# A change to a kernel

A Trainium2 kernel in raw Bass. Each change is traced through the code before it is run; then its result is given, and at the end why.

## The inputs

From the reference program:

~~~python
D_MODEL = 1024
BATCH = 1
SEQ = 512
DEPTH = 1
DEC_BATCH = 8
DEC_SEQ = 4
PAST_LEN = 1024
PAGE_SIZE = 128
NSA_HEADS = 16
NSA_GROUPS = 4
NSA_HPG = NSA_HEADS // NSA_GROUPS
NSA_DK = D_MODEL // NSA_HEADS
CMP_BLOCK = 32
CMP_STRIDE = 16
CMP_HID = 4 * NSA_DK
SEL_BLOCK = 64
N_SEL = 16
WINDOW = 512
FORCE_BONUS = 1e4
N_KV_SLOTS = 4
DIFF_HEADS = 8
DIFF_DD = D_MODEL // (2 * DIFF_HEADS)
DIFF_DV = 2 * DIFF_DD
D_FF = 4 * D_MODEL
NUM_BUCKETS = 32
MAX_DISTANCE = 128
Q_BLOCK = 128
EPS = 1e-6
NEG_INF = -1e30
TINY = 1e-30
SPLIT_SIZES = (NSA_HEADS * NSA_DK, 6 * NSA_GROUPS * NSA_DK, 3 * NSA_HEADS,
               2 * DIFF_HEADS * DIFF_DD, 2 * DIFF_HEADS * DIFF_DD, DIFF_HEADS * DIFF_DV,
               D_MODEL, D_MODEL)
SPLIT_POINTS = tuple(int(v) for v in np.cumsum(SPLIT_SIZES)[:-1])
N_IN = int(sum(SPLIT_SIZES))
kernel_name = "nsa_diffattn_gated_hybrid_step"
~~~

The reference program's inputs, by name, type and shape:

~~~text
x_prompt: float32 [1, 512, 1024]
x_sample: float32 [8, 4, 1024]
cache_nsa_kv: float32 [1, 80, 128, 4, 4, 64]
cache_diff_kv: float32 [1, 80, 128, 2, 8, 128]
cache_nsa_win: float32 [1, 8, 512, 2, 4, 64]
page_table: int32 [8, 8]
rel_bias_table: float32 [32, 24]
attn_norm: float32 [1, 1024]
w_in: float32 [1, 1024, 7728]
nsa_q_gain: float32 [1, 64]
nsa_k_gain: float32 [1, 64]
cmp_pe_k: float32 [1, 32, 64]
cmp_w1_k: float32 [1, 2048, 256]
cmp_w2_k: float32 [1, 256, 64]
cmp_pe_v: float32 [1, 32, 64]
cmp_w1_v: float32 [1, 2048, 256]
cmp_w2_v: float32 [1, 256, 64]
diff_q_gain: float32 [1, 64]
diff_k_gain: float32 [1, 64]
lambda_q1: float32 [1, 64]
lambda_k1: float32 [1, 64]
lambda_q2: float32 [1, 64]
lambda_k2: float32 [1, 64]
diff_subln: float32 [1, 128]
w_o: float32 [1, 1024, 1024]
mlp_norm: float32 [1, 1024]
w_up: float32 [1, 1024, 4096]
w_down: float32 [1, 4096, 1024]
~~~

## The kernel

This version passes the check below. Parts that the changes do not touch are left out, as marked.

~~~python
import math
from contextlib import ExitStack
import numpy as np
import concourse.bass as bass
from concourse import mybir
from concourse.alu_op_type import AluOpType as ALU
F32 = mybir.dt.float32
F32R = mybir.dt.float32r
I32 = mybir.dt.int32
ACT = mybir.ActivationFunctionType
AX = mybir.AxisListType
P = 128
D_MODEL = 1024
SEQ = 512
DEC_B, DEC_T = 8, 4
# ... lines 16 to 19 left out
N_PAGES = PAST // PAGE
HEADS, GROUPS, DK = 16, 4, 64
HPG = HEADS // GROUPS
KVW = GROUPS * DK
CMP_BLOCK, CMP_STRIDE, CMP_HID = 32, 16, 256
# ... lines 25 to 27 left out
DHEADS, DD, DV = 8, 64, 128
D_FF = 4 * D_MODEL
# ... lines 30 to 32 left out
TINY = 1e-30
# ... lines 34 to 36 left out
QT = SEQ // P
TT = QT + 1
CW = 512
BROW = 1556
BTOP = PAST + DEC_T - 1
STRIP = 912
DECW = 1040
class Chain:
    def __init__(self, eng, sem, base=0):
        self.eng, self.sem, self.base, self.n = eng, sem, base, 0
# ... lines 47 to 50 left out
class Space:
# ... lines 52 to 54 left out
    def sb(self, name, shape, dt=F32):
        return self.ctx.enter_context(self.nc.sbuf_tensor(f"{self.stage}_{name}", shape, dt))
    def ctx_sb(self, ctx, name, shape, dt=F32):
        return ctx.enter_context(self.nc.sbuf_tensor(f"{self.stage}_{name}", shape, dt))
    def ps(self, name, shape):
        return self.ctx.enter_context(self.nc.psum_tensor(f"{self.stage}_{name}", shape, F32))
    def sem(self, name):
        self.sems.append(self.nc.alloc_semaphore(f"{self.stage}_{name}"))
        return self.sems[-1]
# ... lines 64 to 71 left out
        self.ident = s.sb("ident", [P, P])
# ... lines 73 to 86 left out
        self.first = s.ctx_sb(ctx, "first", [P, 2 * KT * CW])
# ... lines 88 to 103 left out
        self.win = s.ctx_sb(ctx, "win", [P, 2, WINDOW // P, 2 * KVW])
# ... lines 105 to 121 left out
        rows = slice(ROWS * b, ROWS * (b + 1))
# ... lines 123 to 132 left out
    tok = slice(2 * DEC_T * i + SEQ, 2 * DEC_T * (i + 1) + SEQ)
# ... lines 134 to 145 left out
def win_load(sp, d, g, i):
    for k in range(WINDOW // P):
        for b in range(2):
            sp.dma_start(g.ahead.win[:, b, k, :], d["cache_win"][2 * i + b, P * k:P * (k + 1), :]).then_inc(g.win_in[k], 16)
# ... lines 150 to 162 left out
    rows = d["cache_nsa"].rearrange("n t (h e) -> (n t h) e", h=2)
# ... lines 164 to 169 left out
    return bass.AP(tensor=ap.tensor, offset=ap.offset, ap=[[0, n]] + [list(x) for x in ap.ap][-1:])
# ... lines 171 to 181 left out
NC = len(CHUNKS)
# ... lines 183 to 186 left out
    return bass.AP(tensor=t.tensor, offset=t.offset, ap=[[BROW, HEADS + DHEADS], [1, BROW]])
def bias_strips(d, first, n):
    t = d["kc_s"]
    return bass.AP(tensor=t.tensor, offset=t.offset + first * BROW + BTOP - 384, ap=[[BROW, n], [-1, P], [1, STRIP]])
# ... lines 191 to 198 left out
        ident = shared.ident
# ... lines 200 to 237 left out
        rows = lambda t: P if t < QT else N_DEC
# ... lines 239 to 614 left out
CHP = SEQ // CMP_STRIDE
JP = CMP_STRIDE // 2
# ... lines 617 to 619 left out
def compress(nc, d, shared):
    with ExitStack() as ctx:
# ... lines 622 to 634 left out
        ident, gain = shared.ident, shared.k_gain
# ... lines 636 to 645 left out
        turned, x_hi, x_lo = s.sem("turned"), s.sem("x_hi"), s.sem("x_lo")
# ... lines 647 to 703 left out
        def _(act):
# ... lines 705 to 714 left out
            def gelu(n):
                if n >= 2:
                    act.wait_ge(row_mm, n - 1)
                for ht in range(2):
                    act.wait_ge(hid_mm, 2 * n + ht + 1)
                    nc.scalar.activation(hid[:, n % 2, ht, :], ph[:, 2 * (n % 2) + ht, :], ACT.Gelu_apprx_tanh,
                                         bias=pe_h[:, 2 * (n % 2) + ht:2 * (n % 2) + ht + 1]).then_inc(hid_ready, 1)
# ... lines 722 to 749 left out
        def _(dve):
# ... lines 751 to 769 left out
            def lay_out(v):
                n, jh = divmod(v, 2)
                pair, k = divmod(n, 2)
# ... lines 773 to 777 left out
                src = raw[pair % 2].rearrange("p (b s) e -> p b s e", b=4)
# ... lines 779 to 793 left out
            def low_parts(v):
                if v >= 2:
                    dve.wait_ge(*half_read(v - 2))
                for s2 in range(2):
                    js = slice(2 * s2, 2 * s2 + 2)
                    dve.wait_ge(x_hi, 2 * v + s2 + 1)
                    nc.vector.tensor_tensor(xl[:, v % 2, js, :, 0:P], laid[v % 2][:, js, :, :],
                                            xh[:, v % 2, js, :, 0:P].bitcast(F32), ALU.subtract).then_inc(x_lo, 1)
            def rows(n):
# ... lines 803 to 806 left out
                if k:
                    nc.vector.tensor_copy(out[0:r, 1, :], pc[0:r, 1, 0:KVW]).then_inc(out_ready, 1)
                    return
                dve.wait_ge(squared, n // 2 + 1)
                nc.vector.tensor_reduce(stat[0:r, 0, :], sq[0:r, :].rearrange("p (g e) -> p g e", e=DK),
                                        AX.X, ALU.add).then_inc(summed, 1)
# ... lines 813 to 835 left out
            for k in range(2):
                dve.wait_ge(x_hi, LAID + k + 1)
                nc.vector.tensor_tensor(xpl[k][:, :, 0:P], laid_p[k], xph[k][:, :, 0:P].bitcast(F32), ALU.subtract).then_inc(x_lo, 1)
            rows(N_UNITS - 1)
            for k in range(2):
                dve.wait_ge(turned, k + 1)
# ... lines 842 to 847 left out
        def _(pe):
# ... lines 849 to 879 left out
            for v in range(HALVES):
# ... lines 881 to 890 left out
                for j in range(4):
                    jp = 4 * jh + j
                    for ht in range(2):
                        col = slice(P * ht, P * (ht + 1))
                        o = ph[:, 2 * (n % 2) + ht, :].rearrange("p (g c) -> p g c", g=GROUPS)
                        for half in range(2):
# ... lines 897 to 899 left out
                            first, last = jp == 0 and half == 0, jp == JP - 1 and half == 1
# ... lines 901 to 928 left out
            def hidden_turned(k):
# ... lines 930 to 932 left out
                ins.then_inc(turned, 1)
# ... lines 934 to 939 left out
CHP = SEQ // CMP_STRIDE
HEADS_AT_ONCE = 4
LAM_INIT = 0.8 - 0.6 * math.exp(-0.3 * 0)
def lambda_steps(nc, dve, act_exp_done, lam, lv, step, ready):
# ... lines 944 to 946 left out
    nc.vector.tensor_reduce(lam[:, 1:3], lv[:, 0:2, :], AX.X, ALU.add).then_inc(ready, 1)
# ... lines 948 to 950 left out
def load_head(sp, d, g, h, u):
    tok = lambda ap: ap.rearrange("(t p) c -> p t c", p=P)
    cols = lambda slot: bass.ds(h * P + slot * 1024, P)
    dq, dk, dv, dstrip = head_places(g)
    for dst, src in ((dq[:, u, :, :], tok(d["qd"][0:SEQ, cols(0)])), (dk[:, u, :, :], tok(d["diff_p"][:, cols(0)])),
                     (dv[:, u, :, :], tok(d["diff_p"][:, cols(1)])),
                     (dstrip[:, u, :], d["toep"][bass.ds(h + HEADS, 1), :, 0:SEQ].rearrange("h p x -> (h p) x"))):
        sp.dma_start(dst, src).then_inc(g.h_in[u], 16)
# ... lines 959 to 963 left out
def prompt_attention(nc, d, shared):
    with ExitStack() as ctx:
        s = Space(nc, ctx, "pa")
        q = s.sb("q", [P, 2, QT, HPG * DK])
        ks = s.sb("ks", [P, 2, QT, 2, DK])
        kw = s.sb("kw", [P, 2, QT, 2, DK])
# ... lines 970 to 976 stand in the diff
        q_t = s.sb("q_t", [P, 2, SEQ])
        keys = s.sb("keys", [P, 4, SEQ])
# ... lines 979 to 992 stand in the diff
        merge = s.sb("merge", [P, 2, QT, HPG * DK])
        osq = merge[:, 0, :, :].rearrange("p t (h e) -> p (t h) e", e=DV)
        ident = shared.ident
        lam, lv, gain = shared.ahead.lam, shared.lv, shared.gain
        ps_s = s.ps("ps_s", [P, 4, CW])
        ps_t = s.ps("ps_t", [P, 2, CW])
        ps_o = s.ps("ps_o", [P, 2, CW])
        begun, begun_pe = s.sem("begun"), s.sem("begun_pe")
        g_in = [s.sem(f"g_in{u}") for u in range(2)]
# ... lines 1002 to 1008 stand in the diff
        pool_step = s.sem("pool_step")
# ... lines 1010 to 1018 stand in the diff
            def __init__(self, n):
                h, t = divmod(n, QT)
                self.n, self.h, self.t, self.u, self.width, self.tile = n, h, t, h % HEADS_AT_ONCE, P * (t + 1), n
                self.opens_tile, self.closes_tile = True, True
                self.needs = [("q", h, 0), ("k", h, 0)] if t == 0 else []
                self.lhs = [q_t[x, h % 2, P * t:P * (t + 1)] for x in HALF]
                self.rhs = [keys[x, h % 2, 0:self.width] for x in HALF]
                self.bias = [dstrip[:, self.u, P * (QT - 1 - t):SEQ]] * 2
                self.clamp = 3e38
                self.sums = [rsum[:, n % 8, x, 0:1] for x in range(2)]
                self.values = [dv[:, self.u, k, :] for k in range(t + 1)]
                self.turns = [("p", n, 0)]
# ... lines 1031 to 1067 stand in the diff
        for h in range(1, DHEADS):
            FILL[QT * h - 2] = [("q", h, 0), ("k", h, 0)]
        for g in range(GROUPS):
# ... lines 1071 to 1077 stand in the diff
            for n in (j - LAG, j - LAG + 1):
                if 0 <= n < N:
                    TURN_ORDER += UNITS[n].turns
        TURN = {x: r for r, x in enumerate(TURN_ORDER)}
# ... lines 1082 to 1104 stand in the diff
        @block.sync
        def _(sp):
            def tok(ap):
                return ap.rearrange("(t p) c -> p t c", p=P)
# ... lines 1109 to 1122 stand in the diff
                    sp.dma_start(merge[:, k, :, :], tok(d[name][0:SEQ, HPG * DK * g:HPG * DK * (g + 1)])).then_inc(merge_in, 16)
            load_group(0, 0)
            load_group(1, 1)
            for h in range(HEADS_AT_ONCE, DHEADS):
                sp.wait_ge(combined, QT * (h - HEADS_AT_ONCE + 1))
                load_head(sp, d, shared, h, h % HEADS_AT_ONCE)
            constant_loads(sp, d, shared)
            pair_rows(sp, d, shared, 0)
# ... lines 1131 to 1137 stand in the diff
            load_merge(0)
            for g in range(GROUPS):
                if g + 2 < GROUPS:
                    sp.wait_ge(combined, NH + 2 * QT * (g + 1))
                    load_group(g + 2, g % 2)
                for hp in range(2):
                    sp.wait_ge(merged, 2 * QT * g + QT * (hp + 1))
                    at = HPG * DK * g + P * hp
                    sp.dma_start(tok(d["oa"][0:SEQ, at:at + P]), oa[:, g % 2, :, P * hp:P * (hp + 1)]).then_inc(oa_out[g % 2], 16)
                if g + 1 < GROUPS:
                    load_merge(g + 1)
            for u in range(2):
                sp.wait_ge(oa_out[u], 32 * (GROUPS // 2))
        @block.gpsimd
        def _(pool):
            pool.wait_ge(combined, NH)
            step = Chain(pool, pool_step)
            for t in range(QT):
                for h in range(0, DHEADS, 2):
                    two = slice(h, h + 2)
# ... lines 1158 to 1168 left out
            for g in range(GROUPS):
                two = slice(2 * g, 2 * g + 2)
# ... lines 1171 to 1177 left out
                for hp in range(2):
                    for t in range(QT):
                        mine = oa[:, g % 2, t, P * hp:P * (hp + 1)]
                        pool.wait_ge(combined, NH + 2 * QT * g + QT * hp + t + 1)
                        step(nc.gpsimd.tensor_tensor(mine, mine, merge[:, 0, t, P * hp:P * (hp + 1)], ALU.mult))
                        nc.gpsimd.tensor_tensor(mine, mine, ob[:, t, 2 * g + hp, :], ALU.add).then_inc(merged, 1)
        @block.tensor
        def _(pe):
            def stand():
                pe.sem_inc(begun_pe, 1)
            def place(x):
                r = TURN[x]
# ... lines 1190 to 1197 stand in the diff
                        stand()
                    src = [(dq if kind == "q" else dk)[:, h % HEADS_AT_ONCE, t, :] for t in range(QT)]
                else:
                    g, u = h - DHEADS, (h - DHEADS) % 2
                    if kind == "q" and half == 0:
                        pe.wait_ge(g_in[u], 16 * G_LOADS * (g // 2 + 1))
                        stand()
                    if kind == "q":
                        src = [q[:, u, t, P * half:P * (half + 1)] for t in range(QT)]
                    elif kind == "k":
                        src = [(ks, kw)[half][:, u, t, :, :].rearrange("p a e -> p (a e)") for t in range(QT)]
                    else:
                        src = [kc[:, u, :, :].rearrange("p a e -> p (a e)")]
                bank = place(x)
# ... lines 1212 to 1214 left out
                ins.then_inc(turned, 1)
            def scores(x):
                for need in x.needs:
                    pe.wait_ge(copied[copier[TURN[need]]], copies[TURN[need]])
# ... lines 1219 to 1224 left out
            def turn(x):
                for a, entry in enumerate(x.turns):
                    if x.n < NH:
# ... lines 1228 to 1230 left out
                    stand()
                    bank = place(entry)
                    for k, v in enumerate(x.values):
                        r = v.shape[0]
# ... lines 1235 to 1250 stand in the diff
            def values(x):
                if x.opens_tile and x.tile >= 2:
                    pe.wait_ge(combined, x.tile - 1)
                    stand()
                for a, entry in enumerate(x.turns):
                    pe.wait_ge(copied[copier[TURN[entry]]], copies[TURN[entry]])
# ... lines 1257 to 1282 stand in the diff
                for a in range(2):
                    act.wait_ge(scored, 2 * x.n + a + 1)
                    tile = sc[:, x.n % 6, a, 0:x.width]
                    nc.scalar.activation(tile, tile, ACT.Exp, scale=-1.0, bias=nmax[:, x.n % 6, a:a + 1],
                                         accum_out=x.sums[a]).then_inc(probs, 1)
# ... lines 1288 to 1299 stand in the diff
                act.wait_ge(turned, r + 1)
                if x.n >= NH:
                    act.wait_ge(*free_level(x))
                elif x.free_level > 0:
# ... lines 1304 to 1336 stand in the diff
                step(nc.vector.tensor_scalar(gain[:], gain[:], 1.0 - LAM_INIT, None, ALU.mult))
                step(nc.vector.memset(maps[:], 1.0))
                step(nc.vector.tensor_copy(maps[:, 1:2], lam[:, 0:1]))
            def score(x):
                dve.wait_ge(scores_mm, x.n + 1)
                if x.n >= 6:
                    dve.wait_ge(turned, TURN[UNITS[x.n - 6].turns[-1]] + 1)
                dve.sem_inc(begun, 1)
# ... lines 1345 to 1348 left out
            def fill_copy(x):
                r = TURN[x]
                dve.wait_ge(turned, r + 1)
                out = place_of(x)
                nc.vector.tensor_copy(out, ps_t[:, r % 2, 0:out.shape[1]]).then_inc(copied["dve"], 1)
            def copy(x):
                r = TURN[x.turns[1]]
                dve.wait_ge(turned, r + 1)
                dve.wait_ge(*free_level(x))
                rows, w = x.values[0].shape[0], P * len(x.values)
                nc.vector.tensor_copy(x.p_t[1][0:rows, 0:w], ps_t[0:rows, r % 2, 0:w]).then_inc(copied["dve"], 1)
            def mix_maps(n):
                dve.wait_ge(probs, 2 * n + 4)
                two = slice(n % 8, n % 8 + 2)
# ... lines 1363 to 1367 left out
                for x in UNITS[n:n + 2]:
                    both = sc[:, x.n % 6, :, 0:x.width]
                    nc.vector.scalar_tensor_tensor(out=both[:, 0, :], in0=both[:, 1, :], scalar=mix[:, x.n % 8, 2:3],
                                                   in1=both[:, 0, :], op0=ALU.mult, op1=ALU.add).then_inc(mixed, 1)
            def combine_head(x):
                dve.wait_ge(valued, x.n + 1)
# ... lines 1374 to 1395 stand in the diff
                    if 0 <= n < NH - 2:
                        combine_head(UNITS[n])
                if j < N:
                    score(UNITS[j])
# ... lines 1400 to 1407 stand in the diff
                    combine_head(UNITS[NH - 2])
                if j < N:
                    score(UNITS[j + 1])
                if j == 0:
                    lambdas()
                if NH <= j - LAG + 1 < N:
                    copy(UNITS[j - LAG + 1])
                if j - LAG == NH:
                    combine_head(UNITS[NH - 1])
# ... lines 1417 to 1426 stand in the diff
ROWS = P // 2
NCOL = PAST + DEC_T
CMPS = ROWS
C_GROUP, C_STACK, C_IDX, C_WIN, C_MAP, C_NSA, C_DIFF = 0, 128, 192, 209, 213, 215, 343
# ... lines 1431 to 1446 left out
        half, dh = (r // 32) % 2, (r % 32) // DEC_T
# ... lines 1448 to 1450 left out
def select_weights():
    c0 = np.arange(CMPS)[:, None] * CMP_STRIDE
    s0 = np.arange(N_SLC)[None, :] * SEL_BLOCK
    shared = np.clip(np.minimum(c0 + CMP_BLOCK, s0 + SEL_BLOCK) - np.maximum(c0, s0), 0, None)
# ... lines 1455 to 1458 left out
KEYS_FIRST = 2
def decode_steps():
    out = []
    for i in range(PAIRS):
# ... lines 1463 to 1470 left out
        first = KEYS_FIRST if i + 1 < PAIRS else N_PAGES
        out += key_steps(0, first) + [(i, *x) for x in VALUE_STEPS] + key_steps(first, N_PAGES)
    return out + [(PAIRS - 1, *x) for x in DIFF_STEPS]
def decode_attention(nc, d, shared):
    with ExitStack() as ctx:
        s = Space(nc, ctx, "de")
        sel = shared.big[:].rearrange("p b (k e) -> p b k e", k=N_PAGES)
        ahead = shared.ahead
        win, dk, qn, qd, kc = ahead.win, ahead.dk, ahead.qn, ahead.qd, ahead.kc
# ... lines 1480 to 1487 left out
        vc = s.sb("vc", [P, KVW])
        gates = s.sb("gates", [P, 3])
# ... lines 1490 to 1504 left out
        part = s.sb("part", [P, CW])
        o_n = s.sb("o_n", [P, DK])
        o_d = s.sb("o_d", [P, DV])
        table, ident = shared.table, shared.ident
        ps_t = s.ps("ps_t", [P, 4, CW])
# ... lines 1510 to 1513 left out
        begun, begun_pe = s.sem("begun"), s.sem("begun_pe")
# ... lines 1515 to 1520 left out
        turned, few_mm, few_read, scores_mm, scored = (
            s.sem(n) for n in ("turned", "few_mm", "few_read", "scores_mm", "scored"))
        copied = {"act": s.sem("copied_act"), "dve": s.sem("copied_dve")}
# ... lines 1524 to 1531 left out
        STEPS = decode_steps()
        N = len(STEPS)
        AT = {x: g for g, x in enumerate(STEPS)}
        SEL0, SEL1, WIN0, DIF0, DIF1 = range(5)
        NG = 5
        LAST = [("sel", 3, 0), ("sel", 7, 0), ("win", 3, 0), ("dif", 3, 3), ("dif", 7, 3)]
        GROUP_OF = {}
        for x, (kind, a, b) in enumerate((("sel", 0, 4), ("sel", 4, 8), ("win", 0, 4), ("dif", 0, 4), ("dif", 4, 8))):
# ... lines 1540 to 1543 left out
        pairs = range(PAIRS)
# ... lines 1545 to 1547 left out
        FEW_A = {AT[i, "win_n", 0, 0] + 3: i for i in pairs}
        FEW_B = {AT[i, "dif_n", 0, 3] + 3: i for i in pairs}
        after = lambda table, n: {g + n: i for g, i in table.items()}
        EXP_CMP, GROUP_AT, PG_STEP, SHARE_AT, IMP_STEP = (after(FEW_A, n) for n in (1, 3, 5, 6, 8))
# ... lines 1552 to 1591 left out
        def _(sp):
            def load_new(i):
                new = slice(2 * DEC_T * i, 2 * DEC_T * (i + 1))
                split = lambda ap: ap.rearrange("(b t) e -> t b e", b=2)
                sp.dma_start(sel_n, split(d["nsa_s"][new, 2 * KVW:4 * KVW])).then_inc(new_in, 16)
# ... lines 1597 to 1599 left out
            def load_new_v(i):
                sp.dma_start(vc[:], d["vc_s"][P * i:P * (i + 1), :]).then_inc(new_v_in, 16)
# ... lines 1602 to 1611 left out
            def load_v(pages, i, k):
                if i:
                    sp.wait_ge(dv_read, N_PAGES * (i - 1) + k + 1)
                for b in range(2):
                    sp.dma_start(dv[:, b, k, :], d["cache_diff"][bass.ds(pages[b][k], 1), :, 1024:2048]
                                 .rearrange("n p e -> (n p) e")).then_inc(dv_in[k], 16)
            def load_k(pages, i, k):
                n = N_PAGES * i + k - KEY_PAGES
                if n >= 0:
# ... lines 1621 to 1626 stand in the diff
            for i in range(PAIRS - 1):
                if i:
                    shared.pages.append(page_values(sp, d, shared, i + 1))
                pages, following = shared.pages[i:i + 2]
                sp.wait_ge(q_turned, i + 1)
                sp.wait_ge(turned, AT[i, "cmp", 0, 0] + 1)
# ... lines 1633 to 1682 left out
        def _(pe):
            def stand():
                pe.sem_inc(begun_pe, 1)
            def turn(g):
                i, kind, k, m = STEPS[g]
                bank = ps_t[:, g % 4, :]
                if kind in ("sel", "win"):
                    src, arrived = (sel, sel_in) if kind == "sel" else (win, win_in)
# ... lines 1691 to 1695 left out
                elif kind in ("sel_n", "win_n", "dif_n"):
                    src = {"sel_n": sel_n, "win_n": win_n, "dif_n": dk_n}[kind]
# ... lines 1698 to 1718 left out
                elif kind == "p_sel" or kind == "p_win":
# ... lines 1720 to 1722 left out
                    for x in range(4):
                        cols = slice(P * (4 * k + x), P * (4 * k + x + 1))
# ... lines 1725 to 1738 left out
                ins.then_inc(turned, 1)
            def multiply(g):
                i, kind, k, m = STEPS[g]
                tile = slot[:, g % 4, :]
                pe.wait_ge(copied[owner[g]], level[g])
                ins = None
                if kind in ("sel", "win", "sel_n", "win_n", "cmp", "dif", "dif_n"):
                    bank, at = score_place(i, kind, k)
# ... lines 1747 to 1764 left out
                    for x in range(2):
                        for b in range(2):
                            lhs = qdb[:, i % 2, m + 4 * x, b, :] if kind in ("dif", "dif_n") else qb[:, x, b, :]
# ... lines 1768 to 1886 left out
        def _(dve):
            step = Chain(dve, step_sem)
            def stand():
                dve.sem_inc(begun, 1)
# ... lines 1891 to 1901 left out
            def read(i, x):
                n = NG * i + x
                dve.wait_ge(scores_mm, n + 1)
                bank = ps_s[:, n % 2, :]
                if x in (SEL0, SEL1):
                    cols = slice(CW * x, CW * (x + 1))
# ... lines 1908 to 1912 left out
                else:
                    k = x - DIF0
                    cols = slice(CW * k, CW * (k + 1))
# ... lines 1916 to 2042 left out
HALF = D_FF // 2
FT = HALF // P
WS = 2048
PAIR = TOKENS // 2
def finish(nc, d, shared):
    with ExitStack() as ctx:
# ... lines 2049 to 2063 left out
        more = [w[N_DEC * k:N_DEC * (k + 1), 1, :].rearrange("p (j c) -> p j c", j=4) for k in range(2)]
# ... lines 2065 to 2068 left out
        ident = shared.ident
# ... lines 2070 to 2080 left out
        merged, normed_out, turned, t_hi, t_lo = (s.sem(n) for n in ("merged", "normed", "turned", "t_hi", "t_lo"))
# ... lines 2082 to 2089 left out
        rows = lambda t: P if t < QT else N_DEC
        NU = HALF // 256
# ... lines 2092 to 2100 left out
        TURNS = [(what, t, k) for what, t in (("o", 0), ("o", 1), ("o", 2), ("o", 3), ("h", 0), ("o", 4), ("h", 1), ("h", 2),
                                              ("h", 3), ("h", 4)) for k in range(2)]
        TURN = {x: r for r, x in enumerate(TURNS)}
# ... lines 2104 to 2113 left out
        Y_PARTS = (slice(0, CW), slice(CW, D_MODEL - P))
# ... lines 2115 to 2517 left out
        shared = Shared(nc, ctx)
# ... lines 2519 to 2573 left out
~~~

## The check

Each version is built for the chip and then run in the instruction-level simulator with its race detector on. The run must end, and the outputs must be finite and agree with the reference within bounds. A version can fail by a data race, a semaphore race, a deadlock, NaN or inf, wrong values, a read of memory that it has not written, or a refusal by the build. The simulator fills memory that was never written with NaN and refuses most reads of bytes that still belong to an earlier tile.

## Change 1, to the kernel above

~~~diff
--- before.py
+++ after.py
@@ -970,7 +970,16 @@
         kc = s.sb("kc", [CHP, 2, 2, DK])
         vs = s.sb("vs", [P, 2, QT, DK])
         vw = s.sb("vw", [P, 2, QT, DK])
-        vc = s.sb("vc", [CHP, 2, DK])
+        lent, at = shared.ahead.win[:].rearrange("p b k e -> p (b k e)"), 0
+        borrowed = []
+        for size in (2 * SEQ, HPG * P, HPG * P, 2 * KVW, QT * KVW, 2 * P):
+            borrowed.append(lent[:, at:at + size])
+            at += size
+        q_more = borrowed[0].rearrange("p (h c) -> p h c", h=2)
+        cmp_p, cmp_t = borrowed[1], borrowed[2]
+        v_blocks = borrowed[3].rearrange("p (u c) -> p u c", u=2)
+        cmp_o = borrowed[4].rearrange("p (t h e) -> p t h e", t=QT, h=HPG)
+        o_t = borrowed[5].rearrange("p (h c) -> p h c", h=2)
         strip = s.sb("strip", [P, 2, HPG, STRIP])
         gates = s.sb("gates", [P, 2, QT, HPG * 3])
         dq, dk, dv, dstrip = head_places(shared)
@@ -979,14 +988,14 @@
         kc_t = s.sb("kc_t", [P, 2, CHP])
         sc = s.sb("sc", [P, 6, 2, SEQ])
         p_t = s.sb("p_t", [P, 2, 2, SEQ])
-        pc_t = s.sb("pc_t", [CHP, 2, P])
-        o_t = s.sb("o_t", [P, 2, P])
         nmax = s.sb("nmax", [P, 6, 2])
         rsum = s.sb("rsum", [P, 8, 2, 3])
         maps = s.sb("maps", [P, 2])
-        coef = s.sb("coef", [P, 4, 6])
+        coef = s.sb("coef", [P, 4, 4])
+        cmp_max = s.sb("cmp_max", [P, QT * HPG])
+        cmp_coef = s.sb("cmp_coef", [P, QT * HPG])
         mix = s.sb("mix", [P, 8, 3])
-        part = s.sb("part", [P, 6 * DK])
+        part = s.sb("part", [P, 2, 2, DK])
         oa = s.sb("oa", [P, 2, QT, HPG * DK])
         ob = s.sb("ob", [P, QT, DHEADS, DV])
         ssum = s.sb("ssum", [P, QT * DHEADS])
@@ -1002,7 +1011,8 @@
         h_in = shared.h_in
         scores_mm, scored, probs, mixed, turned, valued = (
             s.sem(n) for n in ("scores_mm", "scored", "probs", "mixed", "turned", "valued"))
-        cmp_done, wide_done, wide_copied = s.sem("cmp_done"), s.sem("wide_done"), s.sem("wide_copied")
+        wide_done, wide_copied = s.sem("wide_done"), s.sem("wide_copied")
+        blocks_zeroed, cmp_ready, cmp_probs = s.sem("blocks_zeroed"), s.sem("cmp_ready"), s.sem("cmp_probs")
         copied = {"act": s.sem("copied_act"), "dve": s.sem("copied_dve")}
         combined, step_sem, lam_dot, lam_exp = s.sem("combined"), s.sem("dve_step"), s.sem("lam_dot"), s.sem("lam_exp")
         oa_out = [s.sem(f"oa_out{u}") for u in range(2)]
@@ -1010,9 +1020,9 @@
         o_sq, o_root, ob_scale = s.sem("o_sq"), s.sem("o_root"), s.sem("ob_scale")
         merge_in, merged = s.sem("merge_in"), s.sem("merged")
         block = ctx.enter_context(nc.Block())
-        NH, NG = DHEADS * QT, 2 * QT * 3
+        NH, NG = DHEADS * QT, 2 * QT * 2
         N = NH + GROUPS * NG
-        G_LOADS, H_LOADS = 12, 4
+        G_LOADS, H_LOADS = 11 + HPG, 4
         HALF = [slice(DK * x, DK * (x + 1)) for x in range(2)]
         first_of = lambda g: NH + NG * g
         class Head:
@@ -1031,37 +1041,32 @@
                 self.p_t = [p_t[:, n % 4 // 2, n % 2, :]]
                 self.out = [ps_o[:, n % 2, 0:DV]]
                 self.free_level = n - 3
+        def q_place(g, hp):
+            return q_t[:, hp, :] if g % 2 else q_more[:, hp, :]
         class Branch:
             def __init__(self, n):
                 g, r = divmod(n - NH, NG)
-                m, br = divmod(r, 3)
+                m, br = divmod(r, 2)
                 hp, t = divmod(m, QT)
                 self.n, self.g, self.hp, self.t, self.br, self.u = n, g, hp, t, br, g % 2
                 self.m, self.tile = 2 * QT * g + m, NH + 2 * QT * g + m
-                self.opens_tile, self.closes_tile = br == 0, br == 2
+                self.opens_tile, self.closes_tile = br == 0, br == 1
                 self.needs = [("q", DHEADS + g, hp)] if r % (NG // 2) == 0 else []
                 if r == 0:
-                    self.needs += [("k", DHEADS + g, 0), ("k", DHEADS + g, 1), ("c", DHEADS + g, 0)]
-                n_keys, first, at = P * (t + 1), P * (QT - 1 - t), 2 * (1 - g % 2)
-                two = [strip[:, self.u, 2 * hp + x, :] for x in range(2)]
-                self.lhs = [q_t[x, hp, P * t:P * (t + 1)] for x in HALF]
-                if br == 0:
-                    c0 = first + CMP_BLOCK - 1
-                    self.width, self.rhs, self.values = CHP, [kc_t[x, self.u, :] for x in HALF], [vc[:, self.u, :]]
-                    self.bias = [x[:, c0:c0 + CMP_STRIDE * (CHP - 1) + 1:CMP_STRIDE] for x in two]
-                else:
-                    v = (vs, vw)[br - 1]
-                    self.width, self.rhs = n_keys, [keys[x, at + br - 1, 0:n_keys] for x in HALF]
-                    self.values = [v[:, self.u, k, :] for k in range(t + 1)]
-                    self.bias = [x[:, first:SEQ] for x in two]
-                self.clamp = 3e38 if br else 1e29
+                    self.needs += [("k", DHEADS + g, 0), ("k", DHEADS + g, 1)]
+                first, at = P * (QT - 1 - t), 2 * (1 - g % 2)
+                v = (vs, vw)[br]
+                self.lhs = [q_place(g, hp)[x, P * t:P * (t + 1)] for x in HALF]
+                self.width = P * (t + 1)
+                self.rhs = [keys[x, at + br, 0:self.width] for x in HALF]
+                self.values = [v[:, self.u, k, :] for k in range(t + 1)]
+                self.bias = [strip[:, self.u, 2 * hp + x, first:SEQ] for x in range(2)]
+                self.clamp = 3e38
                 self.sums = [rsum[:, self.m % 8, x, br:br + 1] for x in range(2)]
                 self.turns = [("p", n, x) for x in range(2)]
-                self.turn_no = self.tile - NH
-                self.p_t = [pc_t[:, x, :] if br == 0 else p_t[:, br - 1, x, :] for x in range(2)]
-                self.out = [ps_o[:, self.tile % 2, 3 * DK * x:3 * DK * x + DK] for x in range(2)]
-                wide = ps_o[:, self.tile % 2, 0:6 * DK].rearrange("p (h c) -> p h c", h=2)[:, :, DK:3 * DK]
-                self.wide, self.wide_part = wide, wide[HALF[max(br, 1) - 1], :, :]
+                self.p_t = [p_t[:, br, x, :] for x in range(2)]
+                self.wide = ps_o[:, self.tile % 2, 0:2 * P].rearrange("p (h c) -> p h c", h=2)
+                self.wide_part = self.wide[HALF[br], :, :]
         UNITS = [Head(n) if n < NH else Branch(n) for n in range(N)]
         LAG = 4
         FILL = {}
@@ -1071,7 +1076,11 @@
             b, x = first_of(g), DHEADS + g
             FILL[b - 4] = [("q", x, 0), ("k", x, 0)]
             FILL[b - 2] = [("k", x, 1), ("c", x, 0)]
-            FILL[b + 2] = [("q", x, 1)]
+            FILL[b] = [("q", x, 1)]
+            FILL[b + 2] = [("cs", x, 0)]
+            FILL[b + 6] = [("cp", x, 0)]
+            FILL[b + 8] = [("co", x, 0), ("co", x, 1)]
+        EXP_CMP, SUM_CMP = ({first_of(g) + n: g for g in range(GROUPS)} for n in (4, 6))
         TURN_ORDER = [("q", 0, 0), ("k", 0, 0)]
         for j in range(0, N + LAG, 2):
             TURN_ORDER += FILL.get(j, [])
@@ -1082,23 +1091,21 @@
         def copier_of(x):
             kind, h, half = x
             early = kind in ("k", "c") and 0 < h <= DHEADS
-            return "act" if kind == "q" or early or (kind == "p" and half == 0) else "dve"
+            return "act" if kind in ("q", "cp") or early or (kind == "p" and half == 0) else "dve"
         copier = [copier_of(x) for x in TURN_ORDER]
         copies = [copier[:r + 1].count(copier[r]) for r in range(len(TURN_ORDER))]
         VALUES_AFTER = {n: [n - 2] for n in range(2, NH)}
         VALUES_AFTER[NH - 1] = [NH - 3, NH - 2]
         VALUES_AFTER[NH] = [NH - 1]
         assert sorted(sum(VALUES_AFTER.values(), [])) == list(range(NH))
-        CLOSED_AFTER = {x.n + 1: x for x in UNITS[NH:] if x.closes_tile}
-        TURNED_BACK_AFTER = {x.n + (3 if x.n + 1 < N else 2): x for x in UNITS[NH:] if x.closes_tile}
         def free_level(x):
-            if x.br == 0:
-                return cmp_done, x.turn_no
-            return (wide_done, x.turn_no) if x.turn_no else (valued, NH)
+            return (wide_done, x.m) if x.m else (valued, NH)
         def place_of(x):
             kind, h, half = x
             if kind == "q":
-                return q_t[:, h % 2 if h < DHEADS else half, :]
+                return q_t[:, h % 2, :] if h < DHEADS else q_place(h - DHEADS, half)
+            if kind == "cp":
+                return cmp_t
             if kind == "k":
                 return keys[:, h % 2 if h < DHEADS else 2 * (1 - (h - DHEADS) % 2) + half, :]
             return kc_t[:, (h - DHEADS) % 2, :]
@@ -1109,14 +1116,17 @@
             def load_group(g, u):
                 q_cols, cols = bass.ds(g * HPG * DK, HPG * DK), lambda slot: bass.ds(g * DK + slot * KVW, DK)
                 pairs = [(q[:, u, :, :], tok(d["q"][0:SEQ, q_cols])), (vs[:, u, :, :], tok(d["nsa_p"][:, cols(3)])),
-                         (vw[:, u, :, :], tok(d["win_p"][:, cols(1)])), (vc[:, u, :], d["vc_p"][:, cols(0)]),
+                         (vw[:, u, :, :], tok(d["win_p"][:, cols(1)])),
                          (strip[:, u, :, :], d["toep"][bass.ds(g * HPG, HPG), :, :].rearrange("h p x -> p h x")),
                          (gates[:, u, :, :], tok(d["g"][0:SEQ, bass.ds(g * HPG * 3, HPG * 3)]))]
                 for k in range(2):
                     pairs += [(ks[:, u, :, k, :], tok(d["nsa_p"][:, cols(2)])), (kw[:, u, :, k, :], tok(d["win_p"][:, cols(0)])),
                               (kc[:, u, k, :], d["kc_p"][:, cols(0)])]
+                pairs += [(v_blocks[CHP * h:CHP * (h + 1), u, DK * h:DK * (h + 1)], d["vc_p"][:, cols(0)]) for h in range(HPG)]
                 assert len(pairs) == G_LOADS
-                for dst, src in pairs:
+                for n, (dst, src) in enumerate(pairs):
+                    if g == 0 and n == len(pairs) - HPG:
+                        sp.wait_ge(blocks_zeroed, 1)
                     sp.dma_start(dst, src).then_inc(g_in[u], 16)
             def load_merge(g):
                 for k, name in enumerate(("ga", "gb")):
@@ -1131,7 +1141,6 @@
             shared.pages = [page_values(sp, d, shared, i) for i in range(2)]
             sp.wait_ge(combined, NH)
             sel_load(sp, d, shared, shared.pages[0], range(N_PAGES))
-            win_load(sp, d, shared, 0)
             for k in range(KEYS_AHEAD):
                 key_load(sp, d, shared, shared.pages[0], 0, k)
             sp.wait_ge(o_sq, 1)
@@ -1190,8 +1199,44 @@
                 if r >= 2:
                     pe.wait_ge(copied[copier[r - 2]], copies[r - 2])
                 return ps_t[:, r % 2, :]
+            def of(entry):
+                return copied[copier[TURN[entry]]], copies[TURN[entry]]
+            def compressed(x):
+                kind, h, half = x
+                g, u = h - DHEADS, (h - DHEADS) % 2
+                if kind == "cs":
+                    pe.wait_ge(*of(("q", h, 0)))
+                    stand()
+                    pe.wait_ge(*of(("q", h, 1)))
+                    stand()
+                    pe.wait_ge(*of(("c", h, 0)))
+                elif kind == "cp":
+                    pe.wait_ge(cmp_probs, g + 1)
+                else:
+                    pe.wait_ge(*of(("cp", h, 0)))
+                stand()
+                bank = place(x)
+                if kind == "cs":
+                    for r in range(QT):
+                        t = QT - 1 - r
+                        for head in range(HPG):
+                            rows = HALF[head % 2]
+                            at = P * r + CHP * head
+                            ins = pe.matmul(bank[:, at:at + CHP], q_place(g, head // 2)[rows, P * t:P * (t + 1)], kc_t[rows, u, :],
+                                            start=True, stop=True)
+                elif kind == "cp":
+                    for r in range(QT):
+                        ins = pe.transpose(bank[:, P * r:P * (r + 1)], cmp_p[:, P * r:P * (r + 1)], ident[:])
+                else:
+                    for r in range(2):
+                        at = P * (2 * half + r)
+                        ins = pe.matmul(bank[:, KVW * r:KVW * (r + 1)], cmp_t[:, at:at + P], v_blocks[:, u, :], start=True, stop=True)
+                ins.then_inc(turned, 1)
             def fill(x):
                 kind, h, half = x
+                if kind in ("cs", "cp", "co"):
+                    compressed(x)
+                    return
                 if h < DHEADS:
                     if kind == "q":
                         pe.wait_ge(h_in[h % HEADS_AT_ONCE], 16 * H_LOADS * (h // HEADS_AT_ONCE + 1))
@@ -1235,16 +1280,20 @@
                         ins = pe.transpose(bank[0:r, P * k:P * (k + 1)], sc[:, x.n % 6, a, P * k:P * k + r], ident[:])
                     ins.then_inc(turned, 1)
             def wide_values(x):
+                pe.wait_ge(combined, x.tile - 1)
+                stand()
                 for unit in (UNITS[x.n - 1], x):
                     for entry in unit.turns:
-                        pe.wait_ge(copied[copier[TURN[entry]]], copies[TURN[entry]])
+                        pe.wait_ge(*of(entry))
+                        stand()
                 for k in range(x.t + 1):
                     for unit in (UNITS[x.n - 1], x):
-                        ins = pe.matmul(unit.wide_part, unit.values[k], p_t[:, unit.br - 1, :, P * k:P * (k + 1)],
+                        ins = pe.matmul(unit.wide_part, unit.values[k], p_t[:, unit.br, :, P * k:P * (k + 1)],
                                         start=k == 0, stop=k == x.t)
                 ins.then_inc(wide_done, 1)
             def turn_back(x):
-                pe.wait_ge(wide_copied, x.turn_no + 1)
+                pe.wait_ge(wide_copied, x.m + 1)
+                stand()
                 for a in range(2):
                     ins = pe.transpose(x.wide[:, a, :], o_t[:, a, :], ident[:])
                 ins.then_inc(valued, 1)
@@ -1257,26 +1306,24 @@
                     for k, v in enumerate(x.values):
                         r = v.shape[0]
                         ins = pe.matmul(x.out[a], x.p_t[a][0:r, P * k:P * (k + 1)], v, start=k == 0, stop=k == len(x.values) - 1)
-                ins.then_inc(valued if x.n < NH else cmp_done, 1)
+                ins.then_inc(valued, 1)
             for x in TURN_ORDER[0:2]:
                 fill(x)
-            for j in range(0, N + LAG + 2, 2):
+            for j in range(0, N + LAG + 6, 2):
                 for n in (j, j + 1):
                     if n < N:
                         scores(UNITS[n])
                 for x in FILL.get(j, []):
                     fill(x)
+                if NH <= j - LAG - 2 < N:
+                    wide_values(UNITS[j - LAG - 1])
                 for n in (j - LAG, j - LAG + 1):
                     if 0 <= n < N:
                         turn(UNITS[n])
                     for v in VALUES_AFTER.get(n, []):
                         values(UNITS[v])
-                    if n in CLOSED_AFTER:
-                        wide_values(CLOSED_AFTER[n])
-                    if NH < n < N and UNITS[n].br == 1:
-                        values(UNITS[n - 1])
-                    if n in TURNED_BACK_AFTER:
-                        turn_back(TURNED_BACK_AFTER[n])
+                    if n == j - LAG and NH <= n - 4 < N:
+                        turn_back(UNITS[n - 3])
         @block.scalar
         def _(act):
             def exps(x):
@@ -1288,12 +1335,14 @@
             def fill_copy(x):
                 r = TURN[x]
                 act.wait_ge(turned, r + 1)
+                if x[0] == "cp" and x[1] > DHEADS:
+                    act.wait_ge(turned, TURN["co", x[1] - 1, 1] + 1)
                 out = place_of(x)
                 nc.scalar.activation(out, ps_t[:, r % 2, 0:out.shape[1]], ACT.Copy).then_inc(copied["act"], 1)
             def wide_copy(x):
-                act.wait_ge(wide_done, x.turn_no + 1)
-                if x.turn_no:
-                    act.wait_ge(valued, NH + x.turn_no)
+                act.wait_ge(wide_done, x.m + 1)
+                if x.m:
+                    act.wait_ge(valued, NH + x.m)
                 nc.scalar.activation(o_t[:], x.wide, ACT.Copy).then_inc(wide_copied, 1)
             def copy(x):
                 r = TURN[x.turns[0]]
@@ -1304,33 +1353,71 @@
                     act.wait_ge(valued, x.free_level)
                 rows, w = x.values[0].shape[0], P * len(x.values)
                 nc.scalar.activation(x.p_t[0][0:rows, 0:w], ps_t[0:rows, r % 2, 0:w], ACT.Copy).then_inc(copied["act"], 1)
-            def copy_and_close(n):
-                copy(UNITS[n])
-                if n - 2 >= NH and UNITS[n].br == 1:
-                    wide_copy(UNITS[n - 2])
             fill_copy(("q", 0, 0))
-            for j in range(0, N + LAG, 2):
+            for j in range(0, N + LAG + 4, 2):
                 if j < N:
                     exps(UNITS[j])
+                if j in EXP_CMP:
+                    act.wait_ge(cmp_ready, EXP_CMP[j] + 1)
+                    nc.scalar.activation(cmp_p, cmp_p, ACT.Exp).then_inc(cmp_probs, 1)
                 for x in FILL.get(j, []):
                     if copier_of(x) == "act":
                         fill_copy(x)
                 if 0 <= j - LAG < N:
-                    copy_and_close(j - LAG)
+                    copy(UNITS[j - LAG])
                 if j < N:
                     exps(UNITS[j + 1])
                 if j == 0:
                     act.wait_ge(lam_dot, 1)
                     nc.scalar.activation(lam[:, 1:3], lam[:, 1:3], ACT.Exp).then_inc(lam_exp, 1)
                 if 0 <= j - LAG + 1 < N:
-                    copy_and_close(j - LAG + 1)
-                if j == NH + NG + 2:
+                    copy(UNITS[j - LAG + 1])
+                if NH <= j - LAG - 2 < N:
+                    wide_copy(UNITS[j - LAG - 1])
+                if j == NH + NG + 6:
                     act.wait_ge(o_sq, 1)
                     nc.scalar.activation(ssum[:], ssum[:], ACT.Sqrt).then_inc(o_root, 1)
-            wide_copy(UNITS[N - 1])
         @block.vector
         def _(dve):
             step = Chain(dve, step_sem)
+            nc.vector.memset(borrowed[3], 0.0).then_inc(blocks_zeroed, 1)
+            def cmp_scores(x):
+                kind, h, half = x
+                g, r = h - DHEADS, TURN[x]
+                dve.wait_ge(turned, r + 1)
+                if g:
+                    dve.wait_ge(turned, TURN["cp", h - 1, 0] + 1)
+                base = strip[:, g % 2, 0, CMP_BLOCK - 1:CMP_BLOCK]
+                bias = bass.AP(tensor=base.tensor, offset=base.offset,
+                               ap=[list(base.ap[0]), [P, QT], [STRIP, HPG], [CMP_STRIDE, CHP]])
+                dve.sem_inc(begun, 1)
+                nc.vector.tensor_tensor(cmp_p.rearrange("p (t h c) -> p t h c", t=QT, h=HPG),
+                                        ps_t[:, r % 2, :].rearrange("p (t h c) -> p t h c", t=QT, h=HPG), bias,
+                                        ALU.add).then_inc(copied["dve"], 1)
+                dve.wait_ge(copied["dve"], copies[r])
+                rows = cmp_p.rearrange("p (n c) -> p n c", c=CHP)
+                step(nc.vector.tensor_reduce(cmp_max[:], rows, AX.X, ALU.max))
+                step(nc.vector.tensor_scalar(cmp_max[:], cmp_max[:], -1e29, None, ALU.max))
+                nc.vector.tensor_tensor(rows, rows, cmp_max[:].unsqueeze(2).to_broadcast([P, QT * HPG, CHP]),
+                                        ALU.subtract).then_inc(cmp_ready, 1)
+            def cmp_sums(g):
+                dve.wait_ge(cmp_probs, g + 1)
+                step(nc.vector.tensor_reduce(cmp_coef[:], cmp_p.rearrange("p (n c) -> p n c", c=CHP), AX.X, ALU.add))
+                step(nc.vector.tensor_scalar(cmp_coef[:], cmp_coef[:], TINY, None, ALU.max))
+                step(nc.vector.reciprocal(cmp_coef[:], cmp_coef[:]))
+                for r in range(QT):
+                    mine = cmp_coef[:, HPG * r:HPG * (r + 1)]
+                    step(nc.vector.tensor_tensor(mine, mine, gates[:, g % 2, QT - 1 - r, 0:3 * HPG:3], ALU.mult))
+            def cmp_outputs(x):
+                kind, h, half = x
+                g, r = h - DHEADS, TURN[x]
+                dve.wait_ge(turned, r + 1)
+                dve.wait_ge(combined, NH + 2 * QT * g)
+                dve.sem_inc(begun, 1)
+                pair = slice(2 * half, 2 * half + 2)
+                nc.vector.tensor_tensor(cmp_o[:, pair, :, :], ps_t[:, r % 2, :].rearrange("p (t h e) -> p t h e", t=2, h=HPG),
+                                        cmp_coef[:, 2 * HPG * half:2 * HPG * (half + 1)].rearrange("p (t h) -> p t h", t=2)
+                                        .unsqueeze(3).to_broadcast([P, 2, HPG, DK]), ALU.mult).then_inc(copied["dve"], 1)
             def lambdas():
                 dve.wait_ge(shared.lv_in, 80)
                 lambda_steps(nc, dve, lam_exp, lam, lv, step, lam_dot)
@@ -1374,22 +1461,24 @@
                 nc.vector.tensor_scalar(ob[:, x.t, x.h, :], x.out[0], mix[:, x.n % 8, 0:1], None, ALU.mult).then_inc(combined, 1)
             def scale_branches(x):
                 dve.wait_ge(probs, 2 * x.n + 2)
-                out = coef[:, x.m % 4, :]
-                step(nc.vector.tensor_scalar(out.rearrange("p (h b) -> p h b", h=2), rsum[:, x.m % 8, :, :], TINY, None, ALU.max))
+                out = coef[:, x.m % 4, :].rearrange("p (h b) -> p h b", h=2)
+                mine = gates[:, x.u, x.t, 6 * x.hp:6 * x.hp + 6].rearrange("p (h b) -> p h b", h=2)[:, :, 1:3]
+                step(nc.vector.tensor_scalar(out, rsum[:, x.m % 8, :, 0:2], TINY, None, ALU.max))
                 step(nc.vector.reciprocal(out, out))
-                step(nc.vector.tensor_tensor(out, out, gates[:, x.u, x.t, 6 * x.hp:6 * x.hp + 6], ALU.mult))
+                step(nc.vector.tensor_tensor(out, out, mine, ALU.mult))
             def combine_branches(x):
-                dve.wait_ge(valued, NH + x.turn_no + 1)
+                dve.wait_ge(valued, NH + x.m + 1)
                 dve.wait_ge(combined, x.tile)
                 if x.g >= 2 and (x.hp, x.t) == (0, 0):
                     dve.wait_ge(oa_out[x.u], 32 * (x.g // 2))
                     dve.sem_inc(begun, 1)
-                step(nc.vector.tensor_tensor(part[:].rearrange("p (b e) -> p b e", e=DK),
-                                             ps_o[:, x.tile % 2, 0:6 * DK].rearrange("p (b e) -> p b e", e=DK),
-                                             coef[:, x.m % 4, :].unsqueeze(2).to_broadcast([P, 6, DK]), ALU.mult))
-                nc.vector.tensor_reduce(oa[:, x.u, x.t, P * x.hp:P * (x.hp + 1)].rearrange("p (h e) -> p h e", h=2),
-                                        part[:].rearrange("p (h b e) -> p h e b", h=2, e=DK),
-                                        AX.X, ALU.add).then_inc(combined, 1)
+                step(nc.vector.tensor_tensor(part[:].rearrange("p h b e -> p (h b) e"),
+                                             ps_o[:, x.tile % 2, 0:2 * P].rearrange("p (b e) -> p b e", e=DK),
+                                             coef[:, x.m % 4, :].unsqueeze(2).to_broadcast([P, 4, DK]), ALU.mult))
+                step(nc.vector.tensor_tensor(part[:, :, 0, :], part[:, :, 0, :], part[:, :, 1, :], ALU.add))
+                nc.vector.tensor_tensor(oa[:, x.u, x.t, P * x.hp:P * (x.hp + 1)].rearrange("p (h e) -> p h e", h=2),
+                                        part[:, :, 0, :], cmp_o[:, QT - 1 - x.t, 2 * x.hp:2 * x.hp + 2, :],
+                                        ALU.add).then_inc(combined, 1)
             fill_copy(("k", 0, 0))
             for j in range(0, N + LAG + 6, 2):
                 for n in (j - 8, j - 7):
@@ -1400,8 +1489,14 @@
                 if 0 <= j - 2 < NH:
                     mix_maps(j - 2)
                 for x in FILL.get(j, []):
-                    if copier_of(x) == "dve":
+                    if x[0] == "cs":
+                        cmp_scores(x)
+                    elif x[0] == "co":
+                        cmp_outputs(x)
+                    elif copier_of(x) == "dve":
                         fill_copy(x)
+                if j in SUM_CMP:
+                    cmp_sums(SUM_CMP[j])
                 if NH <= j - LAG < N:
                     copy(UNITS[j - LAG])
                 if j - LAG == NH:
@@ -1417,10 +1512,9 @@
                 for n in (j - LAG, j - LAG + 1):
                     if NH <= n < N and UNITS[n].closes_tile:
                         scale_branches(UNITS[n])
-                for n in (j - LAG - 4, j - LAG - 3):
-                    if NH <= n < N and UNITS[n].closes_tile:
-                        combine_branches(UNITS[n])
-                if j == NH + NG + 4:
+                if NH <= j - LAG - 4 < N:
+                    combine_branches(UNITS[j - LAG - 3])
+                if j == NH + NG + 8:
                     dve.wait_ge(o_root, 1)
                     nc.vector.reciprocal(ssum[:], ssum[:]).then_inc(ob_scale, 1)
 PAIRS = DEC_B // 2
@@ -1621,6 +1715,7 @@
                     sp.wait_ge(turned, AT[n // N_PAGES, "dif", n % N_PAGES, 3] + 1)
                 key_load(sp, d, shared, pages, i, k)
             load_new(0)
+            win_load(sp, d, shared, 0)
             for k in range(KEYS_AHEAD, KEY_PAGES):
                 load_k(shared.pages[0], 0, k)
             load_new_v(0)
~~~

### Trace

1. Hunks in order.
   - Allocations: `vc`, `pc_t` and the old `o_t` go. Six views are cut from `shared.ahead.win`. `coef` and `part` shrink; `cmp_max` and `cmp_coef` are new.
   - Semaphores: `cmp_done` goes; `blocks_zeroed`, `cmp_ready`, `cmp_probs` arrive. NG becomes 16, G_LOADS 15.
   - Branch: two branches per tile, `q_place`, new `wide`. FILL gains `cs`, `cp`, `co`; `place_of` and `copier_of` follow.
   - sync: `v_blocks` loads; `win_load` moves to decode.
   - tensor: `compressed`, `wide_values`, `turn_back`, loop bounds.
   - scalar: exponent of `cmp_p`, and `wide_copy` moved.
   - vector: memset, `cmp_scores`, `cmp_sums`, `cmp_outputs`, new combine.

2. Borrowed space. `win` is [P, 2, 4, 512], or 4096 words per partition. The views take 1024 + 512 + 512 + 512 + 1024 + 256 = 3840 words, and they are disjoint. The printed loads of `win` now start in decode, after `load_new(0)`. The prompt's final combines depend on all work using these views, and `sp.wait_ge(oa_out[u], 32 * (GROUPS // 2))` closes that chain before sync leaves the block.

3. Who fills `v_blocks`? The vector queue zeroes `borrowed[3]` and increments `blocks_zeroed`. Sync waits at group 0, n = 11, before the first diagonal load, and group 1 follows on the same queue. Head h writes rows 32h to 32h+31 and columns 64h to 64h+63. PE waits for 16·15·(g//2+1), which covers all 15 loads. Reloading for g+2 waits for `combined` to reach NH + 8(g+1), so the `co` reads are over. Off-diagonal zeros are never overwritten.

4. Order on the two `ps_t` banks. For j = b+2, TURN_ORDER holds `cs`, then the p turns of units b-2 and b-1. PE issues scores, fill, wide, turn, in that order. DVE runs fills before copies, and so does ACT, so each `copies[r]` matches its increment. At b+8, `co` 0 and `co` 1 precede the turns on all three engines.

5. Can the tile pipeline deadlock? A pair starting at n0 is turned at j = n0+4, has wide values at n0+6, and is turned back and combined at n0+8. Copies of tile m wait for `wide_done` at m; PE issues tile m-1's wide values in that iteration before tile m's turns. ACT's `wide_copy` at n0+6 waits for turn-back m-1, issued by PE in n0+6 between its two turns. That needs only the `wide_copy` from n0+4. For the last pair, n0 = N-2, wide comes at N+LAG and turn-back at N+LAG+2, inside `range(0, N + LAG + 6, 2)`. No cycle appears.

6. The compressed chain for g = 0, b = 32: `cs` and its DVE add at 34, the exponent at 36, `cp` and sums at 38, `co` and outputs at 40. Each waits on an earlier or same-iteration step. Head NH-1 combines at j = 36, so `combined >= NH` in `cmp_outputs` at 40 is met. For a later g, the previous group's last tile combines at b+6, again before b+8. `cs` reuse of `cmp_p` waits for the earlier `cp` turn, and `cp` reuse of `cmp_t` waits for the earlier `co` 1.

7. Indices. `cs` writes column 128r + 32·head for t = 3-r. The bias starts at 31 + 128r, steps 16 over c, and peaks at 31 + 384 + 496 = 911, inside STRIP = 912. It has three free dimensions. The sum row holds r·4 + head, and gates use 3-r with stride 3. `cmp_o` is read at `QT - 1 - x.t`, which is r. The stored sign of the strip depends on lines 1345 to 1348, which are left out; the new `max(-1e29)` mirrors the old 1e29 clamp, so nothing printed contradicts it.

8. Wide values and turn-back. Branches 0 and 1 write partitions 0-63 and 64-127 of one bank, with K = 128 for both. They are column tiles on different quadrants, and the Trainium skill's PSUM page lets those share a bank. After the transposes, columns are (head, branch, e), which agrees with four coefficients. `combined >= tile - 1` frees the bank. This closes.

9. `cs` inside one bank. The lines are `rows = HALF[head % 2]` and `ins = pe.matmul(bank[:, at:at + CHP], q_place(g, head // 2)[rows, ...], kc_t[rows, u, :], ...)`. For r = 0: head 0 reads partitions 0-63 and writes columns 0-31; head 1 reads 64-127 and writes columns 32-63; head 2 returns to 0-63, and so on for 16 matmuls. The bank is always `ps_t[:, r % 2, :]`, and every output spans all 128 partitions, hence all four quadrants. Is anything between head 0 and head 1? No wait: the last is in `place(x)`, before the loop, and only the final matmul increments `turned`.

10. Is queue order enough there? The Trainium skill's TensorE page says matmuls on distinct row groups run concurrently, starting about 4 ns apart. Its PSUM page says different row tiles may not access one bank at the same time, that software must order them, and that such writes into one bank × quadrant raise a collision. Disjoint columns do not help, since a bank in a partition is one RAM. FIFO completion does not separate overlapping writes.

11. Does an older use settle it? Branch scores also use HALF for both operands, but `ps_s` has four banks of CW and a unit's two tiles can each be 512 wide, so the two halves need separate banks. `co` and `cp` contract over 128 rows, so the row-tile conflict is confined to `cs`. Its accumulate flags are harmless, each matmul being a complete group.

12. Remaining same-engine reads. `cmp_o` is written before a combine in the same iteration, and the combine's chained steps, each waited on, precede the read. `cmp_coef` is closed by `step`. `q_more` for g = 2 is rewritten at j = 60 and j = 64, after group 0's scores and `cs`.

13. Weighing. The one fault met is the unordered alternation of row tiles within one PSUM bank, first at group 0's `cs`, j = 34, on every schedule. Slots, levels and indices otherwise close. The forecast is a PSUM bank conflict, with real doubt whether the check models row tiles of a single engine; if it does not, the version should pass.

Verdict before the run: it fails with a data race (chance of passing: 50 in 100).

### Result

The version failed with a data race.

~~~text
PsumBankConflict: PSUM bank conflict (core 0): PE WRITE(pa_ps_t) and the earlier PE WRITE(pa_ps_t) both use PSUM bank 5, partitions 0-31, and nothing orders them: the earlier instruction is PE instruction #3283 and engine PE is only synchronized with PE instructions through #3269. PSUM collision: two Tensor Engine matmuls from different row tiles (stationary operands at SBUF partitions 0 and 64, tiling mode 64x128) write the same PSUM bank quadrant (partitions 0-127 and 0-127) without ordering. The PE array runs different row tiles of one tiling mode concurrently; on trn2 this is NRT error 1004 (PSUM_COLLISION) at 4 or more fp32 columns per matmul and silently wrong sums at 1-2 columns.
Prior Instruction I-5398 :  PE Matmult wait:S[pa_copied_act]>=49 out=[dt.float32@pa_ps_t_set+512:[[1024, 128], [1, 32]]] in=[dt.float32@pa_kc_t_set:[[64, 64], [1, 32]], dt.float32@all_win_set+384:[[4096, 64], [1, 128]]] start_tensor_calc=True stop_tensor_calc=True tile_size=(64, 128) tile_position=(0, 0) 
Current Instruction I-5399 :  PE Matmult out=[dt.float32@pa_ps_t_set+544:[[1024, 128], [1, 32]]] in=[dt.float32@pa_kc_t_set+4096:[[64, 64], [1, 32]], dt.float32@all_win_set+262528:[[4096, 64], [1, 128]]] start_tensor_calc=True stop_tensor_calc=True tile_size=(64, 128) tile_position=(64, 0) 
~~~

## Trying a fix

Steps 9 and 10 of the trace found this fault. I-5398 and I-5399 are heads 0 and 1 of `cs` at r = 0: columns 512 and 544 of `pa_ps_t`, row tiles 0 and 64. One semaphore between even and odd heads orders them without another bank.

~~~diff
--- before.py
+++ after.py
@@ -1014,4 +1014,5 @@
         wide_done, wide_copied = s.sem("wide_done"), s.sem("wide_copied")
         blocks_zeroed, cmp_ready, cmp_probs = s.sem("blocks_zeroed"), s.sem("cmp_ready"), s.sem("cmp_probs")
+        even_heads = s.sem("even_heads")
         copied = {"act": s.sem("copied_act"), "dve": s.sem("copied_dve")}
         combined, step_sem, lam_dot, lam_exp = s.sem("combined"), s.sem("dve_step"), s.sem("lam_dot"), s.sem("lam_exp")
@@ -1218,11 +1219,16 @@
                 bank = place(x)
                 if kind == "cs":
-                    for r in range(QT):
-                        t = QT - 1 - r
-                        for head in range(HPG):
-                            rows = HALF[head % 2]
-                            at = P * r + CHP * head
-                            ins = pe.matmul(bank[:, at:at + CHP], q_place(g, head // 2)[rows, P * t:P * (t + 1)], kc_t[rows, u, :],
-                                            start=True, stop=True)
+                    for side in range(2):
+                        rows = HALF[side]
+                        if side:
+                            pe.wait_ge(even_heads, g + 1)
+                        for r in range(QT):
+                            t = QT - 1 - r
+                            for head in range(side, HPG, 2):
+                                at = P * r + CHP * head
+                                ins = pe.matmul(bank[:, at:at + CHP], q_place(g, head // 2)[rows, P * t:P * (t + 1)], kc_t[rows, u, :],
+                                                start=True, stop=True)
+                        if side == 0:
+                            ins.then_inc(even_heads, 1)
                 elif kind == "cp":
                     for r in range(QT):
~~~

Each `cs` issues eight matmuls on partitions 0-63, waits for the last of them, then issues eight on 64-127, so only one row tile is in flight in the bank. The level g + 1 matches one increment per group, and the wait needs only earlier PE work. Columns and the final `turned` increment stay. The remaining risks are one more semaphore and a later fault that the first one hid, such as the sign of the strip in left-out lines. Chance of passing: 82 in 100.

The patched version passed the check.

The run confirms that the two row tiles are now ordered and that no second fault shows; outputs agreed, so the feared strip sign raised no error. The patched version was not run on a chip. The patch cures the fault: `pe.wait_ge(even_heads, g + 1)` separates the two sets of matmuls. It gives up only the overlap between even and odd heads inside `cs`. No other printed place needs mending.

## Why change 1 failed

The deciding rule is on the Trainium skill's PSUM page: different row tiles may not access one bank at the same time, and software must order them. Disjoint columns do not help. Before the change the compressed scores went through `scores` like the other branches, likely with a bank for each half; the placing lines are left out.

A chip would be harmed: each matmul writes 32 columns, and from 4 fp32 columns up the page gives error 1004.

The trace in hindsight. The forecast was right, at even odds. Steps 9 and 10 decided it. Step 4 is false in "on all three engines": `copier_of` gives `co` to "dve", so ACT handles no `co` entry; the order it argues still holds on PE and DVE. Step 7 left the strip's stored sign to left-out lines, and the patched version, which keeps that addition, gave values within bounds. Step 11 inferred the score banks, since the lines of `scores` that place its outputs are left out. The first result settles the doubt in step 13: the check does model row tiles of one engine. The trace named no second fault, and the patched version showed none.

When matmuls that contract over fewer than 128 rows are packed into one PSUM bank, check the operands' start partitions: different row tiles of one tiling mode that write the same bank and quadrant need separate banks or an explicit ordering, even when their columns are disjoint.
